# Reordering and re-pacing the projection stream that runs beside the four attention groups

A Trainium2 kernel in Tile, reviewed for correctness before it was run.

## The reference

~~~python
import math
import jax
import jax.numpy as jnp
from jax import lax
import numpy as np
D_MODEL = 1024
BATCH = 1
SEQ = 512
DEPTH = 1
HG_HEADS = 8
HG_DK = 128
HG_DV = 128
HG_WIDTH = HG_HEADS * HG_DK
HG_VWIDTH = HG_HEADS * HG_DV
HG_CHUNK = 64
NSA_HEADS = 16
NSA_KV = 4
NSA_GROUP = NSA_HEADS // NSA_KV
NSA_DH = 64
NSA_WIDTH = NSA_HEADS * NSA_DH
NSA_KVW = NSA_KV * NSA_DH
CMP_LEN = 32
CMP_STRIDE = 16
CMP_HIDDEN = 256
SEL_BLOCK = 64
SEL_TOPK = 16
WINDOW = 512
Q_BLOCK = 64
ROPE_THETA = 500000.0
ROPE_DIM = NSA_DH // 4
D_FF = 4 * D_MODEL
PLE_DIM = 256
EPS = 1e-6
NEG = -1e30
IN_SIZES = [HG_WIDTH, HG_WIDTH, HG_VWIDTH, HG_VWIDTH,
            NSA_WIDTH, 6 * NSA_KVW, 3 * NSA_HEADS,
            D_MODEL, D_MODEL]
N_IN = int(sum(IN_SIZES))
SPLIT_POINTS = [int(v) for v in np.cumsum(IN_SIZES)[:-1]]
kernel_name = "hybrid_hgrn2_nsa_sandwich_block"
def rms_norm(x, w):
    xf = x.astype(jnp.float32)
    y = xf * lax.rsqrt(jnp.mean(xf * xf, axis=-1, keepdims=True) + EPS)
    return y.astype(x.dtype) * w
def masked_softmax(s, mask):
    s = jnp.where(mask, s.astype(jnp.float32), NEG)
    pr = jax.nn.softmax(s, axis=-1)
    return jnp.where(mask, pr, 0.0)
def rope_tables(T):
    half = ROPE_DIM // 2
    inv = jnp.asarray(ROPE_THETA ** (-np.arange(half) * 2.0 / ROPE_DIM), jnp.float32)
    ang = jnp.arange(T, dtype=jnp.float32)[:, None] * inv[None, :]
    return jnp.cos(ang), jnp.sin(ang)
def apply_partial_rope(x, cos, sin):
    half = ROPE_DIM // 2
    extra = x.ndim - 3
    shp = (cos.shape[0],) + (1,) * extra + (half,)
    c = cos.reshape(shp).astype(x.dtype)
    s = sin.reshape(shp).astype(x.dtype)
    x1 = x[..., :half]
    x2 = x[..., half:ROPE_DIM]
    rest = x[..., ROPE_DIM:]
    return jnp.concatenate([x1 * c - x2 * s, x2 * c + x1 * s, rest], axis=-1)
def hgrn2_mixer(q, f_pre, i_in, g, lb, gnorm_w):
    B, T, _ = q.shape
    n = T // HG_CHUNK
    f32 = jnp.float32
    qf = jax.nn.silu(q.astype(f32)) * (HG_DK ** -0.5)
    forget = lb + (1.0 - lb) * jax.nn.sigmoid(f_pre.astype(f32))
    k = 1.0 - forget
    logf = jnp.log(forget)
    def heads(t, d):
        return t.reshape(B, n, HG_CHUNK, HG_HEADS, d).transpose(1, 0, 3, 2, 4)
    qc, kc, lc = heads(qf, HG_DK), heads(k, HG_DK), heads(logf, HG_DK)
    vc = heads(i_in.astype(f32), HG_DV)
    causal = jnp.tril(jnp.ones((HG_CHUNK, HG_CHUNK), dtype=bool))
    def step(S, inp):
        qj, kj, vj, lj = inp
        b = jnp.cumsum(lj, axis=2)
        o_inter = jnp.einsum('bhtk,bhkv->bhtv', qj * jnp.exp(b), S)
        rel = b[:, :, :, None, :] - b[:, :, None, :, :]
        decay = jnp.exp(jnp.where(causal[:, :, None], rel, -jnp.inf))
        A = jnp.einsum('bhtk,bhsk,bhtsk->bhts', qj, kj, decay)
        o = o_inter + jnp.einsum('bhts,bhsv->bhtv', A, vj)
        b_last = b[:, :, -1:, :]
        S = jnp.exp(b_last[:, :, 0, :, None]) * S + jnp.einsum(
            'bhsk,bhsv->bhkv', kj * jnp.exp(b_last - b), vj)
        return S, o
    S0 = jnp.zeros((B, HG_HEADS, HG_DK, HG_DV), f32)
    _, o = lax.scan(step, S0, (qc, kc, vc, lc))
    o = o.transpose(1, 0, 3, 2, 4).reshape(B, T, HG_HEADS, HG_DV)
    gh = g.astype(f32).reshape(B, T, HG_HEADS, HG_DV)
    o = rms_norm(o, gnorm_w.astype(f32)) * jax.nn.silu(gh)
    return o.reshape(B, T, HG_VWIDTH).astype(q.dtype)
def nsa_mixer(q, kc, vc, ks, vs, kw, vw, gates, pe_k, pe_v, wk1, wk2, wv1, wv2):
    B, T, _ = q.shape
    G, R, Dh = NSA_KV, NSA_GROUP, NSA_DH
    scale = Dh ** -0.5
    cos, sin = rope_tables(T)
    q = q.reshape(B, T, G, R, Dh) * scale
    q_rot = apply_partial_rope(q, cos, sin)
    kvh = lambda t: t.reshape(B, T, G, Dh)
    ks = apply_partial_rope(kvh(ks), cos, sin)
    kw = apply_partial_rope(kvh(kw), cos, sin)
    n_cmp = (T - CMP_LEN) // CMP_STRIDE + 1
    blk_idx = np.arange(n_cmp)[:, None] * CMP_STRIDE + np.arange(CMP_LEN)[None, :]
    cmp_end = blk_idx[:, -1]
    def compress(t, pe, w1, w2):
        blocks = kvh(t)[:, blk_idx] + pe[:, None, :]
        flat = blocks.transpose(0, 1, 3, 2, 4).reshape(B, n_cmp, G, CMP_LEN * Dh)
        out = jax.nn.gelu(flat @ w1) @ w2
        return out.transpose(0, 2, 1, 3)
    k_cmp = compress(kc, pe_k, wk1, wk2)
    v_cmp = compress(vc, pe_v, wv1, wv2)
    n_sel = T // SEL_BLOCK
    top = min(SEL_TOPK, n_sel)
    sel_start = np.arange(n_sel) * SEL_BLOCK
    overlap = jnp.asarray(((blk_idx[:, :1] < sel_start[None, :] + SEL_BLOCK)
                           & (cmp_end[:, None] >= sel_start[None, :])).astype(np.float32))
    ks_blocks = ks.transpose(0, 2, 1, 3).reshape(B, G, n_sel, SEL_BLOCK * Dh)
    vs_blocks = kvh(vs).transpose(0, 2, 1, 3).reshape(B, G, n_sel, SEL_BLOCK * Dh)
    sel_ids = jnp.arange(n_sel)
    pad = ((0, 0), (0, 0), (WINDOW, 0), (0, 0))
    kw_pad = jnp.pad(kw.transpose(0, 2, 1, 3), pad)
    vw_pad = jnp.pad(kvh(vw).transpose(0, 2, 1, 3), pad)
    q_all = q.transpose(0, 2, 3, 1, 4)
    qr_all = q_rot.transpose(0, 2, 3, 1, 4)
    def block(c):
        s0 = c * Q_BLOCK
        t_pos = s0 + jnp.arange(Q_BLOCK)
        qb = lax.dynamic_slice_in_dim(q_all, s0, Q_BLOCK, axis=3)
        qr = lax.dynamic_slice_in_dim(qr_all, s0, Q_BLOCK, axis=3)
        s = jnp.einsum('bgrqd,bgnd->bgrqn', qb, k_cmp)
        p_cmp = masked_softmax(s, cmp_end[None, :] <= t_pos[:, None])
        o_cmp = jnp.einsum('bgrqn,bgnd->bgrqd', p_cmp, v_cmp)
        imp = jnp.einsum('bgrqn,ns->bgqs', p_cmp, overlap)
        cur = t_pos // SEL_BLOCK
        forced = ((sel_ids[None, :] == 0) | (sel_ids[None, :] == cur[:, None])
                  | (sel_ids[None, :] == cur[:, None] - 1))
        causal_blk = sel_ids[None, :] * SEL_BLOCK <= t_pos[:, None]
        imp = jnp.where(forced, jnp.inf, imp)
        imp = jnp.where(causal_blk, imp, -jnp.inf)
        _, idx = lax.top_k(imp, top)
        flat_idx = idx.reshape(B, G, Q_BLOCK * top, 1)
        kg = jnp.take_along_axis(ks_blocks, flat_idx, axis=2).reshape(
            B, G, Q_BLOCK, top * SEL_BLOCK, Dh)
        vg = jnp.take_along_axis(vs_blocks, flat_idx, axis=2).reshape(
            B, G, Q_BLOCK, top * SEL_BLOCK, Dh)
        key_pos = (idx[..., None] * SEL_BLOCK + jnp.arange(SEL_BLOCK)).reshape(
            B, G, Q_BLOCK, top * SEL_BLOCK)
        m_sel = (key_pos <= t_pos[None, None, :, None])[:, :, None]
        s = jnp.einsum('bgrqd,bgqkd->bgrqk', qr, kg)
        o_sel = jnp.einsum('bgrqk,bgqkd->bgrqd', masked_softmax(s, m_sel), vg)
        kwb = lax.dynamic_slice_in_dim(kw_pad, s0, WINDOW + Q_BLOCK, axis=2)
        vwb = lax.dynamic_slice_in_dim(vw_pad, s0, WINDOW + Q_BLOCK, axis=2)
        wpos = s0 - WINDOW + jnp.arange(WINDOW + Q_BLOCK)
        diff = t_pos[:, None] - wpos[None, :]
        m_win = (diff >= 0) & (diff < WINDOW) & (wpos[None, :] >= 0)
        s = jnp.einsum('bgrqd,bgkd->bgrqk', qr, kwb)
        o_win = jnp.einsum('bgrqk,bgkd->bgrqd', masked_softmax(s, m_win), vwb)
        return o_cmp, o_sel, o_win
    o_cmp, o_sel, o_win = lax.map(block, jnp.arange(T // Q_BLOCK))
    to_bthd = lambda o: o.transpose(1, 0, 4, 2, 3, 5).reshape(B, T, NSA_HEADS, Dh)
    gt = jax.nn.sigmoid(gates.astype(jnp.float32)).reshape(B, T, 3, NSA_HEADS, 1)
    out = (gt[:, :, 0] * to_bthd(o_cmp) + gt[:, :, 1] * to_bthd(o_sel)
           + gt[:, :, 2] * to_bthd(o_win))
    return out.reshape(B, T, NSA_WIDTH).astype(q.dtype)
def setup_inputs(seed: int = 0) -> dict:
    key = jax.random.key(seed)
    k = jax.random.split(key, 24)
    f32 = jnp.float32
    nrm = lambda kk, shape, sc: jax.random.normal(kk, shape, f32) * sc
    gain = lambda kk, n: 1.0 + 0.05 * jax.random.normal(kk, (DEPTH, n), f32)
    return {
        "x": nrm(k[0], (BATCH, SEQ, D_MODEL), 1.0),
        "p": nrm(k[1], (DEPTH, BATCH, SEQ, PLE_DIM), 1.0),
        "w_in": nrm(k[2], (DEPTH, D_MODEL, N_IN), D_MODEL ** -0.5),
        "w_branch_a": nrm(k[3], (DEPTH, HG_VWIDTH, D_MODEL), HG_VWIDTH ** -0.5),
        "w_branch_b": nrm(k[4], (DEPTH, NSA_WIDTH, D_MODEL), NSA_WIDTH ** -0.5),
        "w_out": nrm(k[5], (DEPTH, D_MODEL, D_MODEL), D_MODEL ** -0.5),
        "norm_pre_mix": gain(k[6], D_MODEL),
        "norm_post_mix": gain(k[7], D_MODEL),
        "norm_pre_mlp": gain(k[8], D_MODEL),
        "norm_post_mlp": gain(k[9], D_MODEL),
        "hg_lb_logits": nrm(k[10], (DEPTH + 1, HG_WIDTH), 0.5),
        "hg_gnorm": gain(k[11], HG_DV),
        "cmp_pe_k": nrm(k[12], (DEPTH, CMP_LEN, NSA_DH), 0.1),
        "cmp_pe_v": nrm(k[13], (DEPTH, CMP_LEN, NSA_DH), 0.1),
        "cmp_wk1": nrm(k[14], (DEPTH, CMP_LEN * NSA_DH, CMP_HIDDEN), (CMP_LEN * NSA_DH) ** -0.5),
        "cmp_wk2": nrm(k[15], (DEPTH, CMP_HIDDEN, NSA_DH), CMP_HIDDEN ** -0.5),
        "cmp_wv1": nrm(k[16], (DEPTH, CMP_LEN * NSA_DH, CMP_HIDDEN), (CMP_LEN * NSA_DH) ** -0.5),
        "cmp_wv2": nrm(k[17], (DEPTH, CMP_HIDDEN, NSA_DH), CMP_HIDDEN ** -0.5),
        "w_up": nrm(k[18], (DEPTH, D_MODEL, D_FF), D_MODEL ** -0.5),
        "w_down": nrm(k[19], (DEPTH, D_FF, D_MODEL), D_FF ** -0.5),
        "w_ple": nrm(k[20], (DEPTH, PLE_DIM, D_MODEL), PLE_DIM ** -0.5),
        "w_ple_gate": nrm(k[21], (DEPTH, D_MODEL, D_MODEL), D_MODEL ** -0.5),
        "norm_ple": gain(k[22], D_MODEL),
    }
def reference(x, p, w_in, w_branch_a, w_branch_b, w_out, norm_pre_mix, norm_post_mix,
              norm_pre_mlp, norm_post_mlp, hg_lb_logits, hg_gnorm, cmp_pe_k, cmp_pe_v,
              cmp_wk1, cmp_wk2, cmp_wv1, cmp_wv2, w_up, w_down, w_ple, w_ple_gate,
              norm_ple):
    lower_bounds = jnp.cumsum(jax.nn.softmax(hg_lb_logits.astype(jnp.float32), axis=0), axis=0)
    h = x
    for i in range(DEPTH):
        u = rms_norm(h, norm_pre_mix[i])
        proj = u @ w_in[i]
        hq, hf, hi, hg, nq, nkv, ngate, ga, gb = jnp.split(proj, SPLIT_POINTS, axis=-1)
        kc, vc, ks, vs, kw, vw = jnp.split(nkv, 6, axis=-1)
        y_a = hgrn2_mixer(hq, hf, hi, hg, lower_bounds[i], hg_gnorm[i])
        y_b = nsa_mixer(nq, kc, vc, ks, vs, kw, vw, ngate, cmp_pe_k[i], cmp_pe_v[i],
                        cmp_wk1[i], cmp_wk2[i], cmp_wv1[i], cmp_wv2[i])
        merged = (jax.nn.sigmoid(ga) * (y_a @ w_branch_a[i])
                  + jax.nn.sigmoid(gb) * (y_b @ w_branch_b[i]))
        h = h + rms_norm(merged @ w_out[i], norm_post_mix[i])
        v = rms_norm(h, norm_pre_mlp[i])
        ff = jnp.square(jax.nn.relu(v @ w_up[i])) @ w_down[i]
        h = h + rms_norm(ff, norm_post_mlp[i])
        e = (p[i] @ w_ple[i]) * jax.nn.sigmoid(h @ w_ple_gate[i])
        h = h + rms_norm(e, norm_ple[i])
    return h
_drawn_inputs = setup_inputs
def setup_inputs(seed=0):
    import zlib
    import numpy as np
    out = dict(_drawn_inputs(seed))
    spreads = {}
    factors = {'cmp_pe_k': 8.0}
    for name, (base, spread) in spreads.items():
        noise = np.random.default_rng([zlib.crc32(name.encode()), seed]).standard_normal(out[name].shape)
        drawn = base * np.exp(spread * noise) if base else spread * noise
        out[name] = jnp.asarray(drawn.astype(out[name].dtype))
    for name, factor in factors.items():
        out[name] = (out[name] * factor).astype(out[name].dtype)
    return out
~~~

## The kernel before

This version passed the check below.

Parts that the change does not touch are left out, as marked.

~~~python
from contextlib import ExitStack
import concourse.bass as bass
import concourse.tile as tile
from concourse import mybir
from concourse._compat import with_exitstack
FT = mybir.dt.float32
FR = mybir.dt.float32r
BF = mybir.dt.bfloat16
U8 = mybir.dt.uint8
AF = mybir.ActivationFunctionType
OP = mybir.AluOpType
AX = mybir.AxisListType
PSUM = bass.MemoryType.PSUM
DRAM = bass.MemoryType.DRAM
T = 512
D = 1024
NT = 4
NK = 8
EPS = 1e-6
HG = 8
C_KC, C_VC, C_KS, C_VS, C_KW, C_VW = (5120 + 256 * i for i in range(6))
C_NQ, C_GATE, C_GA, C_GB = 4096, 6656, 6704, 7728
@with_exitstack
def hybrid_layer(ctx: ExitStack, tc: tile.TileContext, x, p, w_in, w_branch_a, w_branch_b, w_out,
# ... lines 25 to 34 left out
    const = ctx.enter_context(tc.tile_pool(name="const", bufs=1))
    wpool = [tc.alloc_tile_pool(name="wts", bufs=3, side="right")]
    scr = ctx.enter_context(tc.tile_pool(name="scr", bufs=1, space=DRAM))
# ... lines 38 to 41 left out
    ident = const.tile([128, 128], FT, name="ident")
    identr = const.tile([128, 128], FR, name="identr")
    half = const.tile([128, 4], FT, name="half")
# ... lines 45 to 53 left out
    def behind(m, first, why):
        tc.add_manual_dep(m.ins, first.ins.name, mybir.DependencyInfo(
            mybir.DependencyClass.NoSync, mybir.DependencyReason.DATA), reason=why)
    def mark(m, w=1.0):
        marks.append((m.ins, w + (marks[-1][1] if marks else 0.0)))
    def spread(scale=1.0):
        n = len(rec)
        for i, ins in enumerate(rec):
            pos = i / n * scale * marks[-1][1] if marks else 0
            after = next((a for a, w in marks if w >= pos), None)
            if after is not None and i:
                tc.add_manual_dep(ins, after.name, mybir.DependencyInfo(
# ... lines 66 to 68 left out
    def mm3(ps, lh, ll, rh, rl, first, last):
        rec.append(pe.matmul(ps, lh, rh, start=first, stop=False).ins)
        pe.matmul(ps, lh, rl, start=False, stop=False)
        pe.matmul(ps, ll, rh, start=False, stop=last)
# ... lines 73 to 75 left out
    RAWS, PAIRS = (2, 4), (3, 3, 4)
# ... lines 77 to 80 left out
    def raw_tile():
        i, pl = w_pool("raw")
        return pl.tile([128, 1024], FT, name="raw", tag="raw", bufs=RAWS[i])
    lows = []
    def pair_of(src, a, b):
        i, pl = w_pool("pair")
        hi, lo = (pl.tile([128, 1024], FR, name=n, tag=n, bufs=PAIRS[i])[:, :a * b].rearrange(
            "p (a b) -> p a b", a=a) for n in ("whi", "wlo"))
        lows.append(w_split[0](hi, lo, src))
        return hi, lo
    def weights(parts, shape):
# ... lines 92 to 98 left out
    def job_t(w, c0, mov, psp, m=128):
        hi, lo = w_simple(w, 0, NK, c0, m)
        ps = psp.tile([128, 512], FT, name="ps", tag="main")
# ... lines 102 to 104 left out
    def job_n(chunks, stat, psp, evac):
        for t in range(NT):
            ps = psp.tile([128, 512], FT, name="ps", tag="main")
            s = slice(t * 128, t * 128 + 128)
            k = 0
            for hi, lo in chunks:
                o = ps[:, :hi.shape[2]]
                for i in range(hi.shape[1]):
                    rec.append(pe.matmul(o, stat[0][:, k, s], hi[:, i], start=(k == 0), stop=False).ins)
                    pe.matmul(o, stat[0][:, k, s], lo[:, i], start=False, stop=False)
                    pe.matmul(o, stat[1][:, k, s], hi[:, i], start=False, stop=(k == NK - 1))
                    k += 1
            evac(t, o)
    def n_chunks(w, cols, rows=(4, 4), k=0):
        res = []
        for nk in rows:
            parts, c = [], 0
            for c0, n in cols:
                parts.append((k_rows(w, k * 128, nk, c0, n), (0, 128), (0, nk), (c, c + n)))
                c += n
            res.append(weights(parts, (nk, c)))
            k += nk
        return res
    def rstd(dst, ss, eps, pool_):
        m = pool_.tile(list(ss.shape), FT, name="ms", tag="ms")
        dve.tensor_scalar(m, ss, 1.0 / D, eps, op0=OP.mult, op1=OP.add)
        pool.tensor_tensor(dst, m, half[:, :ss.shape[1]], op=OP.pow)
    def transpose4(psp, srcs, tag="tr"):
        ps = psp.tile([128, 512], FT, name="tr", tag=tag)
# ... lines 134 to 136 left out
    ut_pool = tc.alloc_tile_pool(name="ut", reuse_waits="tile", bufs=1)
    uh = ut_pool.tile([128, NK, 512], FR, name="uh")
    ul = ut_pool.tile([128, NK, 512], FR, name="ul")
    mainp = tc.alloc_tile_pool(name="mainp", reuse_waits="tile", bufs=2, space=PSUM)
    with tc.tile_pool(name="pre", reuse_waits="tile", bufs=2) as pre, \
            tc.tile_pool(name="prep", reuse_waits="tile", bufs=2, space=PSUM) as prep:
        xs = [pre.tile([128, D], FT, name="xt", bufs=4) for _ in range(NT)]
        wrow = pre.tile([1, D], FT, name="wrow", bufs=1)
        ones = pre.tile([1, 128], FT, name="ones", bufs=1)
# ... lines 146 to 153 left out
        wps = prep.tile([128, D], FT, name="wps", bufs=1)
# ... lines 155 to 157 left out
        for t in range(NT):
            sq = pre.tile([128, D], FT, name="sq")
            ss = pre.tile([128, 1], FT, name="ss")
            rs = pre.tile([128, 1], FT, name="rs")
            act.activation(sq, xs[t], AF.Square, accum_out=ss)
            rstd(rs, ss, EPS, pre)
            un = pre.tile([128, D], FT, name="un")
            for g in range(2):
                c = slice(g * 512, g * 512 + 512)
                m = dve.scalar_tensor_tensor(un[:, c], xs[t][:, c], rs, wps[:, c], op0=OP.mult, op1=OP.mult)
                if t == 0 and g == 1:
                    for low in lows:
                        behind(low, m, "norm first")
# ... lines 171 to 173 left out
    gA_d = scr.tile([8, 128, 512], FT, name="gA_d")
    gB_d = scr.tile([8, 128, 512], FT, name="gB_d")
    yh_d = scr.tile([128, 8, 512], FT, name="yh_d")
    yl_d = scr.tile([128, 8, 512], FT, name="yl_d")
    def gate_tanh(c0, dst, pl, m0, m1):
        for m in range(m0, m1):
            pb = job_t(w_in, c0 + m * 128, (uh, ul), mainp)
            tg = pl.tile([128, 512], FT, name="gt", tag="gt")
            act.activation(tg, pb, AF.Tanh, scale=0.5)
            act.dma_start(dst[m], tg)
    ns_keep = tc.alloc_tile_pool(name="nsk", reuse_waits="tile", bufs=1, side="right")
    bd = ns_keep.tile([128, 4, 64], FT, name="bd")
    pool.memset(bd, 0.0)
    vch = ns_keep.tile([128, 2, 4, 128], FR, name="vch")
    pool.memset(vch.bitcast(FT), 0.0)
    gate = ns_keep.tile([128, NT, 48], FT, name="gate")
    cmask = ns_keep.tile([128, NT, 32], FT, name="cmask")
    sp.dma_start(cmask, c_cmask.rearrange("(t p) n -> p t n", p=128))
    valid = ns_keep.tile([128, NT], FT, name="valid")
    dve.memset(valid, 1.0)
    dve.tensor_scalar(valid[:, 0:1], cmask[:, 0, 0:1], 0.0, None, op0=OP.is_equal)
    rope = ns_keep.tile([128, NT, 32], FT, name="rope")
    sp.dma_start(rope, c_rope.rearrange("(t p) n -> p t n", p=128))
    causal = ns_keep.tile([128, 128], FR, name="causal")
    cf = ns_keep.tile([128, 128], FT, name="cf")
    sp.dma_start(cf, c_causal)
    dve.tensor_copy(causal, cf)
    hgc = tc.alloc_tile_pool(name="hgc", bufs=1)
    cp = tc.alloc_tile_pool(name="cp", reuse_waits="tile", bufs=1)
    prp = tc.alloc_tile_pool(name="prp", reuse_waits="tile", bufs=2, space=PSUM)
    def main_ps():
        return mainp.tile([128, 512], FT, name="ps", tag="main")
    def cmp_ps():
        return prp.tile([128, 512], FT, name="cps", tag="cp")
    pets = []
    for b in range(2):
        pet = cp.tile([128, 16], FT, name=f"pet{b}")
        pen = cp.tile([16, 128], FT, name="pen")
# ... lines 212 to 214 left out
        act.copy(pet, pp[:, :16])
        pets.append(pet)
    def cmp_load(b):
        kcd = [cp.tile([128, 512], FT, name=f"kcd{g}", bufs=2) for g in range(4)]
# ... lines 219 to 225 left out
    def cmp_core(b, kcd):
        pet = pets[b]
        ph = cmp_ps()
        for a in range(2):
            xh = cp.tile([128, 8, 4, 32], FR, name="xh", bufs=2)
            xl = cp.tile([128, 8, 4, 32], FR, name="xl", bufs=2)
            for g in range(4):
                xf = cp.tile([128, 8, 32], FT, name="xf", bufs=2)
                pool.memset(xf[:, :, 31:32], 0.0)
                kv = kcd[g].rearrange("p (n j two) -> p j n two", j=8, two=2)
                dve.tensor_add(xf[:, :, 0:31], kv[:, :, a:a + 31, 0],
                               pet[:, 8 * a:8 * a + 8, None].to_broadcast([128, 8, 31]))
                split(xh[:, :, g], xl[:, :, g], xf)
            for c in range(2):
                hi, lo = w_simple(cmp_w1[b], (2 * a + c) * 512, 4, 0, 256)
                for k in range(4):
                    J = 4 * c + k
                    mm3(ph[:, :256], xh[:, J].rearrange("p g n -> p (g n)"),
                        xl[:, J].rearrange("p g n -> p (g n)"), hi[:, k], lo[:, k],
                        a == 0 and J == 0, a == 1 and J == 7)
        return ph
    def cmp_out(b, ph):
        hx = cp.tile([128, 256], FT, name="hx")
        act.copy(hx, ph[:, :256])
        ht = cp.tile([128, 256], FT, name="ht")
# ... lines 251 to 258 left out
        hT = cp.tile([128, 2, 128], FT, name="hT")
        act.copy(hT, pt[:, :256].rearrange("p (a b) -> p a b", a=2))
        w2 = cp.tile([128, 2, 128], FT, name="w2")
# ... lines 262 to 272 left out
        else:
# ... lines 274 to 277 left out
            vc = cp.tile([32, 4, 64], FT, name="vc")
# ... lines 279 to 283 left out
    ns = tc.alloc_tile_pool(name="ns", reuse_waits="tile", bufs=2, side="right")
    def rope_apply(xn, t, H):
# ... lines 286 to 288 left out
        a = ns.tile([128, H, 16], FT, name="ra", tag=f"ra{H}")
        b = ns.tile([128, H, 16], FT, name="rb", tag=f"rb{H}")
# ... lines 291 to 296 left out
    def tr_r(srcs):
        ps = trp[0].tile([128, 512], FR, name="trr", tag=trp[1])
# ... lines 299 to 302 left out
    def after(m):
        tc.add_manual_dep(m.ins, marks[-1][0].name, mybir.DependencyInfo(
            mybir.DependencyClass.NoSync, mybir.DependencyReason.DATA), reason="stream")
    def stream_n(chunks, evac, ahead):
        for t in range(NT):
            ps = mainp.tile([128, 512], FT, name="ps", tag="main")
            s = slice(t * 128, t * 128 + 128)
            k = 0
            for c, (hi, lo) in enumerate(chunks):
                o = ps[:, :hi.shape[2]]
                for i in range(hi.shape[1]):
# ... lines 314 to 318 left out
                    yield 1
                ahead(t == 3 and c + 1)
            evac(t, o)
    def stream_t(pair, evac, ahead):
        ps = mainp.tile([128, 512], FT, name="ps", tag="main")
# ... lines 324 to 332 left out
    def kv_job(pr, ck, cv, kdst, vdst, chunks=None, stream=None):
        KH, KL, V = [], [], vdst
        st = ns.tile([128, 2, NT, 2, 128], FR, name="stage", bufs=STAGES)
        hn, ln = st[:, 0], st[:, 1]
        def evac(t, ps):
            kn = ns.tile([128, 2, 64], FT, name="knat")
# ... lines 339 to 351 left out
        def keys():
            for j in range(2):
                for src, dst, e in ((hn, KH, 0), (ln, KL, 1)):
# ... lines 355 to 358 left out
                    else:
                        dve.tensor_copy(kt, ps)
                    dst.append(kt)
                    yield True
        return (KH, KL, V), keys(), evac
# ... lines 364 to 367 left out
    def q_main(g, stream=False):
        qsn = ns.tile([128, NT, 4, 128], FR, name="stage", bufs=STAGES)
        qn = ns.tile([128, NT, 256], FT, name="qn", bufs=1)
        def evac(t, ps):
            act.activation(qn[:, t], ps[:, :256], AF.Copy, scale=0.125)
            if g == 0:
                act.activation(gate[:, t], ps[:, 256:304], AF.Tanh, scale=0.5)
                dve.tensor_scalar(gate[:, t], gate[:, t], 1.0, None, op0=OP.add)
                dve.tensor_scalar(gate[:, t, 0:16], gate[:, t, 0:16], valid[:, t:t + 1], None, op0=OP.mult)
            q4 = qn[:, t].rearrange("p (h d) -> p h d", h=4)
            ra = rope_apply(q4, t, 4)
            act.copy(qsn[:, t, :, 0:16], ra)
            act.copy(qsn[:, t, :, 16:64], q4[:, :, 16:64])
            dve.tensor_sub(qsn[:, t, :, 64:80], ra, qsn[:, t, :, 0:16])
            dve.tensor_sub(qsn[:, t, :, 80:128], q4[:, :, 16:64], qsn[:, t, :, 16:64])
        cols = [(C_NQ + g * 256, 256)]
        if stream:
            return qsn, qn, evac
        job_n(n_chunks(w_in, cols) if g else n_chunks(w_in, cols + [(C_GATE, 48)], (3, 3, 2)),
              (uh, ul), mainp, evac)
        return qsn, qn
    def q_rest(qsn, qn, qs, qt):
        qs += [ns.tile([128, 512], FR, name="qs", tag="qs", bufs=8) for _ in range(4)]
        for h in range(4):
            ps = tr_r([qsn[:, t, h] for t in range(NT)])
            if h % 2:
                act.copy(qs[h], ps.bitcast(FT))
# ... lines 395 to 397 left out
        for i in range(2):
            ps = trp[0].tile([128, 512], FT, name="trq", tag=trp[1])
            for t in range(NT):
                m = pe.transpose(ps[:, t * 128:t * 128 + 128], qn[:, t, i * 128:i * 128 + 128], ident)
            mark(m)
            qq = ns.tile([128, 512], FT, name="qt", bufs=2)
            act.copy(qq, ps)
            qt.append(qq)
            yield True
    def cmp_soft(g, qt):
        pc = trp[0].tile([128, 512], FT, name="pc", tag=trp[1])
# ... lines 409 to 413 left out
        sc = ns.tile([128, NT, 4, 32], FT, name="sc", bufs=1)
# ... lines 415 to 417 left out
        mx = ns.tile([128, 16], FT, name="cmx")
# ... lines 419 to 421 left out
        sm = ns.tile([128, 16], FT, name="csm")
        dve.tensor_reduce(sm, s3, axis=AX.X, op=OP.add)
        rc = ns.tile([128, 16], FT, name="crc")
        dve.reciprocal(rc, sm)
        dve.tensor_mul(rc.rearrange("p (t h) -> p t h", t=4), rc.rearrange("p (t h) -> p t h", t=4),
                       gate[:, :, 4 * g:4 * g + 4])
        pool.tensor_mul(s3, s3, rc[:, :, None].to_broadcast([128, 16, 32]))
        return sc
    def cmp_probs(sc, chl):
        for t in range(NT):
            pct = trp[0].tile([128, 512], FT, name="pct", tag=trp[1])
# ... lines 433 to 435 left out
            if t % 2 == 0:
                chl.append(ns.tile([128, 512], FR, name="chl", bufs=4))
# ... lines 438 to 440 left out
            yield True
    def queries(g, qm, qs, chl):
        qt = []
        yield from q_rest(*qm, qs, qt)
# ... lines 445 to 447 left out
    def attend(g, qs, chl, kvs):
        P2, j = divmod(g, 2)
        def scores(t, br):
            KH, KL, V = kvs[br]
            q, nk = slice(t * 128, t * 128 + 128), (t + 1) * 128
            Ps, sums = [], at.tile([128, 4], FT, name="sums", bufs=4)
            nm = at.tile([128, 4], FT, name="nm", bufs=3)
            n = max(1, 512 // nk)
            for h0 in range(0, 4, n):
                bank = nsp.tile([128, 512], FT, name="ps_s", tag="sc")
                ps = bank[:, :n * nk].rearrange("p (h k) -> p h k", h=n)
                for i in range(n):
                    for K in (KH, KL):
                        pe.matmul(ps[:, i], qs[h0 + i][:, q], K[j][:, :nk], start=(i == 0 and K is KH),
                                  stop=False, skip_group_check=True)
                mark(pe.matmul(ps[:, :, nk - 128:nk], identr, causal[:, None, :].to_broadcast([128, n, 128]),
                               start=False, stop=True, skip_group_check=True), n * nk / 512)
                dve.tensor_reduce(nm[:, h0:h0 + n], ps, axis=AX.X, op=OP.max, negate=True)
                for i in range(n):
                    h = h0 + i
                    pt = at.tile([128, 512], FT, name="P", bufs=8)
                    act.activation(pt[:, :nk], ps[:, i], AF.Exp, bias=nm[:, h:h + 1],
                                   accum_out=sums[:, h:h + 1])
                    Ps.append(pt)
            r = at.tile([128, 4], FT, name="r", bufs=4)
            dve.reciprocal(r, sums)
            gi = 16 * (br + 1) + 4 * g
            gs = gate[:, t, gi:gi + 4]
            dve.tensor_scalar(r[:, 3:4], r[:, 3:4], gs[:, 3:4], None, op0=OP.mult)
            for h in range(4):
# ... lines 478 to 483 left out
        def values(t, br, Ps, py):
            V = kvs[br][2]
            for kt in range(t + 1):
                ps = transpose4(nsp, [Ps[h][:, kt * 128:kt * 128 + 128] for h in range(4)])
                hi = at.tile([128, 512], FR, name="pth")
                lo = at.tile([128, 512], FR, name="ptl")
                split(hi, lo, ps)
                pe.matmul(py, V[j][:, kt], hi, start=(br == 0 and kt == 0), stop=False)
                mark(pe.matmul(py, V[j][:, kt], lo, start=False, stop=False), 1.0)
                yield True
        def store(t, py):
            q = slice(t * 128, t * 128 + 128)
            a, b = slice(j * 64, j * 64 + 64), slice(64 - j * 64, 128 - j * 64)
            tmp = at.tile([128, 512], FT, name="ytmp", bufs=1)
            act.activation(tmp[a], py[b], AF.Copy, scale=0.5)
            dve.scalar_tensor_tensor(tmp[a], py[a], 0.5, tmp[a], op0=OP.mult, op1=OP.add)
            yh = at.tile([128, 512], FR, name="yh", bufs=1)
# ... lines 501 to 507 left out
        pend = scores(*steps[0])
        yield True
        for i, (t, br) in enumerate(steps):
            nxt = scores(*steps[i + 1]) if i + 1 < len(steps) else None
            if br == 0:
                py = nsp.tile([128, 512], FT, name="py", tag="py")
            units = values(t, br, pend, py)
            pend = nxt
            for kt in range(t + 1):
                next(units)
                if br and kt == t:
                    pe.matmul(py, vch[:, t % 2, g], chl[t // 2], start=False, stop=True)
                    store(t, py)
                yield True
    def ks_tiles():
        return [[ns.tile([128, 512], FR, name="kt", bufs=8) for _ in range(4)] for _ in range(2)]
    def kv_tiles(pl):
        return ([[pl.tile([128, 512], FR, name="kt", bufs=8) for _ in range(4)] for _ in range(2)],
                [[pl.tile([128, 4, 128], FR, name="V", bufs=4) for _ in range(2)] for _ in range(2)])
    kv_dst = [kv_tiles(ns)]
    STAGES = 2
    def kv(pr, br, chunks=None, stream=None):
        return kv_job(pr, (C_KS, C_KW)[br], (C_VS, C_VW)[br], kv_dst[pr][0][br], kv_dst[pr][1][br], chunks, stream)
    gp = tc.alloc_tile_pool(name="gp", reuse_waits="tile", bufs=2)
    k0, keys, _ = kv(0, 0, first_chunks)
    whole(keys)
    kcd = cmp_load(0)
    lbl = cp.tile([16, 128], FT, name="lbl")
    sp.dma_start(lbl, hg_lb_logits.rearrange("l (h c) -> (l h) c", c=128))
    lbp = cmp_ps()
    pe.transpose(lbp[:, :16], lbl, ident[:16, :16])
    lbt = cp.tile([128, 16], FT, name="lbt")
    dve.tensor_copy(lbt, lbp[:, :16])
    lbd = cp.tile([128, 8], FT, name="lbd")
    dve.tensor_sub(lbd, lbt[:, 0:8], lbt[:, 8:16])
    act.activation(lbd, lbd, AF.Tanh, scale=0.5)
    lba = hgc.tile([128, 8], FT, name="lba")
    lbb = hgc.tile([128, 8], FT, name="lbb")
    lbn = hgc.tile([128, 8], FT, name="lbn")
    dve.tensor_scalar(lba, lbd, -0.25, 0.25, op0=OP.mult, op1=OP.add)
    dve.tensor_scalar(lbb, lbd, 0.25, 0.75, op0=OP.mult, op1=OP.add)
    dve.tensor_scalar(lbn, lba, -1.0, None, op0=OP.mult)
    masks = hgc.tile([128, 576], U8, name="masks")
    maskf = cp.tile([128, 576], FT, name="maskf")
    sp.dma_start(maskf, c_masks)
    dve.tensor_copy(masks, maskf)
    gnr = hgc.tile([128, 128], FT, name="gnr")
    sp.dma_start(gnr, row_bcast(hg_gnorm, 128))
    dve.tensor_scalar(gnr, gnr, 0.5, None, op0=OP.mult)
    vcd = cmp_load(1)
    k1, keys, _ = kv(0, 1)
    whole(keys)
    ph = cmp_core(0, kcd)
    q0, qt0, c0 = [], [], []
    whole(q_rest(*q_main(0), q0, qt0))
    gate_tanh(C_GB, gB_d, gp, 0, 1)
    cmp_out(0, ph)
    ph = cmp_core(1, vcd)
    sc0 = cmp_soft(0, qt0)
    cmp_out(1, ph)
    whole(cmp_probs(sc0, c0))
    gate_tanh(C_GB, gB_d, gp, 1, 2)
    gate_tanh(C_GB, gB_d, gp, 2, 3)
    gp.release()
    cp.release()
    prp.release()
    kv2 = tc.alloc_tile_pool(name="kv2", reuse_waits="tile", bufs=1)
    kv_dst.append(kv_tiles(kv2))
    trp[:] = [mainp, "main"]
    nsp = tc.alloc_tile_pool(name="nsp", reuse_waits="tile", bufs=2, space=PSUM)
    at = gp = tc.alloc_tile_pool(name="at", reuse_waits="tile", bufs=2, side="right")
    w_split[0] = split_by_transfer
    rec.clear()
    jobs = [("q", 1), ("kv", 0), ("q", 2), ("kv", 1), ("gate", C_GB, gB_d, 3), ("q", 3)]
    jobs += [("gate", C_GB, gB_d, m) for m in range(4, 8)] + [("gate", C_GA, gA_d, m) for m in range(3)]
    def chunk_list(job):
        if job[0] == "gate":
            return [lambda: w_simple(w_in, 0, NK, job[1] + job[3] * 128, 128)]
        cols = [(C_NQ + job[1] * 256, 256)]
        if job[0] == "kv":
            cols = [((C_KS, C_KW)[job[1]] + 128, 128), ((C_VS, C_VW)[job[1]] + 128, 128)]
        return [lambda k=k: n_chunks(w_in, cols, (4,), k)[0] for k in (0, 4)]
    todo = [(i, f) for i, job in enumerate(jobs) for f in chunk_list(job)]
    ready = {i: [] for i in range(len(jobs))}
    live = [0]
    def prepare():
        while todo and live[0] < 3:
            i, f = todo.pop(0)
            ready[i].append(f())
            live[0] += 1
    def ahead(done):
        if done:
            live[0] -= 1
        prepare()
    pieces, kb = [], [None, None]
    group = {0: (q0, c0)}
    def main_stream():
        for i, job in enumerate(jobs):
            if job[0] == "gate":
                def evac(ps, job=job):
                    tg = gp.tile([128, 512], FT, name="gt", tag="gt")
                    act.activation(tg, ps, AF.Tanh, scale=0.5)
                    act.dma_start(job[2][job[3]], tg)
                yield from stream_t(ready[i][0], evac, ahead)
            elif job[0] == "kv":
                kb[job[1]], keys, evac = kv(1, job[1], stream=True)
                yield from stream_n(ready[i], evac, ahead)
                pieces.insert(0, keys)
            else:
                qsn, qn, evac = q_main(job[1], True)
                yield from stream_n(ready[i], evac, ahead)
                group[job[1]] = [], []
                pieces.append(queries(job[1], (qsn, qn), *group[job[1]]))
    total, used, n = 288, [0], [0]
    stream = main_stream()
    def units(a, count):
        for _ in range(count):
            next(a)
            n[0] += 1
            while pieces:
                if next(pieces[0], None):
                    break
                pieces.pop(0)
            while used[0] < total * n[0] / 80:
                w = next(stream, None)
                if w is None:
                    break
                used[0] += w
    marks.clear()
    prepare()
    a = attend(0, *group[0], (k0, k1))
    next(a)
    for g in range(4):
        units(a, 17)
        nxt = None
        if g < 3:
            nxt = attend(g + 1, *group[g + 1], (k0, k1) if g == 0 else kb)
            next(nxt)
        units(a, 3)
        a = nxt
    whole(stream)
    rec.clear()
    marks.clear()
    w_split[0] = split
    kv2.release()
    at.release()
    nsp.release()
    ns.release()
    ns_keep.release()
    yb_hi = tc.alloc_tile_pool(name="ybh", reuse_waits="tile", bufs=1, side="right")
    ybh = yb_hi.tile([128, 8, 512], FR, name="ybh", tag="yh")
    yt_pool = tc.alloc_tile_pool(name="yt", reuse_waits="tile", bufs=1, side="right")
    yah = yt_pool.tile([128, 8, 512], FR, name="yah")
    yal = yt_pool.tile([128, 8, 512], FR, name="yal")
    hg = tc.alloc_tile_pool(name="hg", reuse_waits="tile", bufs=2)
    hgp = tc.alloc_tile_pool(name="hgp", reuse_waits="tile", bufs=2, space=PSUM)
    ATs = []
    for i in range(2):
        at = hg.tile([128, 4, 128], FT, name=f"at{i}", bufs=1)
        pool.memset(at, 0.0)
        ATs.append(at)
    def second(ap, b):
        return ap.rearrange("p (c n two b) -> p c n two b", c=4, two=2, b=b)[:, :, :, 1, :]
    def hgrn_main(pr):
        v = hg.tile([128, NT, 256], FT, name="v")
        job_n(n_chunks(w_in, [(2048 + pr * 256, 256)]), (uh, ul), mainp,
              lambda t, ps: act.copy(v[:, t], ps))
        g2 = hg.tile([128, NT, 256], FT, name="g2")
        def evac_g(t, ps):
            tg = hg.tile([128, 256], FT, name="tg")
            act.activation(tg, ps, AF.Tanh, scale=0.5)
            dve.scalar_tensor_tensor(tg, tg, 1.0, ps, op0=OP.add, op1=OP.mult)
            pool.tensor_mul(g2[:, t].rearrange("p (j c) -> p j c", j=2),
                            tg.rearrange("p (j c) -> p j c", j=2),
                            gnr[:, None, :].to_broadcast([128, 2, 128]))
        job_n(n_chunks(w_in, [(3072 + pr * 256, 256)]), (uh, ul), mainp, evac_g)
        heads = []
        for j in range(2):
            h = 2 * pr + j
            pf = job_t(w_in, 1024 + h * 128, (uh, ul), mainp)
            th = hg.tile([128, 512], FT, name="th")
            act.activation(th, pf, AF.Tanh, scale=0.5)
            f = hg.tile([128, 512], FT, name="f", bufs=4)
            dve.tensor_scalar(f, th, lba[:, h:h + 1], lbb[:, h:h + 1], op0=OP.mult, op1=OP.add)
            ks = hg.tile([128, 512], FT, name="ks", bufs=4)
            dve.tensor_scalar(ks, th, lbn[:, h:h + 1], lba[:, h:h + 1], op0=OP.mult, op1=OP.add)
            pq = job_t(w_in, h * 128, (uh, ul), mainp)
            tq = hg.tile([128, 512], FT, name="tq")
            act.activation(tq, pq, AF.Tanh, scale=0.5)
            qa = hg.tile([128, 4, 192], FT, name="qa", bufs=4)
            q0 = qa[:, :, 0:128]
            dve.scalar_tensor_tensor(q0, tq.rearrange("p (c t) -> p c t", c=4), 1.0,
                                     pq.rearrange("p (c t) -> p c t", c=4), op0=OP.add, op1=OP.mult)
            qp = hg.tile([128, 512], FT, name="qp", bufs=4)
            pool.tensor_mul(qp.rearrange("p (c t) -> p c t", c=4), q0,
                            f.rearrange("p (c t) -> p c t", c=4))
            act.copy(qa[:, :, 128:192].rearrange("p c (n b) -> p c n b", b=1), second(qp, 1))
            heads.append((f, ks, qa, qp))
        return heads, v, g2
    def hgrn_head(h, f, ks, qa, qp, v, g2):
        j = h % 2
        at = ATs[j]
        def products(mov):
            ps = hgp.tile([128, 4, 256], FT, name="lev", tag="lev", bufs=2)
# ... lines 712 to 740 left out
        tot = hg.tile([128, 256], FT, name="tot1")
        dve.tensor_mul(tot, tv[:, :, 0], tv[:, :, 1])
        yield True
        for b in (2, 8, 32):
            n = 128 // b
            mov = hg.tile([128, 4, 192], FT, name="mov", bufs=3)
# ... lines 747 to 759 left out
            sf = hg.tile([128, n, 3], FT, name=f"sf{b}")
# ... lines 761 to 763 left out
            nt = hg.tile([128, n], FT, name=f"tot{b}")
# ... lines 765 to 772 left out
        pk = hgp.tile([128, 512], FT, name="pk", tag="misc")
# ... lines 774 to 776 left out
        kn = hg.tile([128, 384], FT, name="kn", bufs=1)
        act.copy(kn, pk[:, :384])
        vj = v[:, :, j * 128:(j + 1) * 128]
        pu = hgp.tile([128, 512], FT, name="pu", tag="misc")
# ... lines 781 to 785 left out
        S = hg.tile([128, 3, 128], FT, name="S")
# ... lines 787 to 790 left out
        po = hgp.tile([128, 512], FT, name="po", tag="misc")
# ... lines 792 to 798 left out
        sq = hg.tile([128, 512], FT, name="hsq", bufs=1)
        act.activation(sq, po, AF.Square)
        ss = hg.tile([128, 4], FT, name="ss")
        dve.tensor_reduce(ss, sq.rearrange("p (c d) -> p c d", c=4), axis=AX.X, op=OP.add)
        ms = hg.tile([128, 4], FT, name="hms")
        dve.tensor_scalar(ms, ss, 1.0 / 128, EPS * 512.0, op0=OP.mult, op1=OP.add)
        rs = hg.tile([128, 4], FT, name="hrs")
        pool.tensor_tensor(rs, ms, half, op=OP.pow)
        yield True
        y = hg.tile([128, 4, 128], FT, name="y", bufs=1)
# ... lines 809 to 814 left out
    for pr in range(4):
# ... lines 816 to 821 left out
        live = [hgrn_head(2 * pr + j, *heads[j], v, g2) for j in range(2)]
        while live:
            live = [g for g in live if next(g, None) is not None]
    gate_tanh(C_GA, gA_d, hg, 3, 8)
    spread(1)
    hgp.release()
# ... lines 828 to 830 left out
    hpool = tc.alloc_tile_pool(name="hp", reuse_waits="tile", bufs=1)
    facc = hpool.tile([128, NT, D], FT, name="facc")
    h1_d = scr.tile([NT, 128, D], FT, name="h1_d")
    pw_d = scr.tile([NT, 128, D], FT, name="pw_d")
    wty = tc.alloc_tile_pool(name="wty", reuse_waits="tile", bufs=3)
    mg = tc.alloc_tile_pool(name="mg", reuse_waits="tile", bufs=1)
    mgh = mg.tile([128, 8, 512], FR, name="mgh")
    mgl = mg.tile([128, 8, 512], FR, name="mgl")
    yb_pool = tc.alloc_tile_pool(name="yb", reuse_waits="tile", bufs=1)
    ybl = yb_pool.tile([128, 8, 512], FR, name="ybl", tag="yl")
# ... lines 841 to 844 left out
    with tc.tile_pool(name="mm", reuse_waits="tile", bufs=2, side="right") as mm:
# ... lines 846 to 850 left out
        ahead = [weights_a(m) for m in range(2)]
        ahead.append(weights_b(0))
        wpool.append(wty)
        turn["raw"], turn["pair"] = [0, 1, 1], [0, 1]
        for k in range(8):
            sp.dma_start(ybl[:, k].bitcast(FT), yl_d[:, k])
        gated = {}
        for br, m in steps:
            g = mm.tile([128, 512], FT, name="tab"[:1] + "ab"[br], bufs=4 if br == 0 else 2)
            pool.dma_start(g, (gA_d, gB_d)[br][m])
            w = ahead.pop(0) if ahead else (weights_a, weights_b)[br](m)
            ps = mainp.tile([128, 512], FT, name="ps", tag="main")
            y = ((yah, yal), (ybh, ybl))[br]
# ... lines 864 to 875 left out
    tp = ctx.enter_context(tc.tile_pool(name="tp", reuse_waits="tile", bufs=2, space=PSUM))
    af = tc.alloc_tile_pool(name="af", reuse_waits="tile", bufs=1, side="right")
    A11, A12, S3, A22 = (tuple(m[:, k:k + 4, c:c + 256] for m in (mgh, mgl))
                         for c in (0, 256) for k in (0, 4))
    S1, S2, S4 = (tuple(af.tile([128, 4, 256], FR, name=f"{n}{e}") for e in "hl")
                  for n in ("s1", "s2", "s4"))
    formed = []
    def row(pool_, w, name, r=None):
        r = pool_.tile([128, D], FT, name=name, bufs=1) if r is None else r
# ... lines 885 to 893 left out
    def rows_of(ch, stat, nk, c, t, evac, n0=0, n1=512):
        ps = tp.tile([128, 512], FT, name="acc", tag="acc", bufs=3)[:, n0:n1]
# ... lines 896 to 909 left out
    def sumsq(pl, src, dst):
        sq = pl.tile([128, 512], FT, name="sqs", bufs=1)
        act.activation(sq, src, AF.Square, accum_out=dst)
    def rms(pl, ss, eps, n=2):
        b = pl.tile([128, 1], FT, name="rsa")
        r = pl.tile([128, 1], FT, name="rsr")
        dve.tensor_scalar(b, ss[:, 0:1], 1.0 / D, eps, op0=OP.mult, op1=OP.add)
        for i in range(1, n):
            a, b = b, pl.tile([128, 1], FT, name="rsb", bufs=3)
# ... lines 919 to 925 left out
    with tc.tile_pool(name="wo", reuse_waits="tile", bufs=2, side="right") as wo:
        pn = wo.tile([128, D], FT, name="xt").rearrange("p (t c) -> p t c", t=NT)
        sp.dma_start(pn, p.rearrange("(t q) c -> q t c", q=128))
        pth = wo.tile([128, 2, 512], FR, name="pth", bufs=1)
        ptl = wo.tile([128, 2, 512], FR, name="ptl", bufs=1)
# ... lines 931 to 935 left out
        sss = [wo.tile([128, 2], FT, name="ssz", bufs=4) for _ in range(NT)]
        def evac_o(c, t, ps):
# ... lines 938 to 942 left out
            xt = wo.tile([128, D], FT, name="xt")
            pool.dma_start(xt, x[t * 128:(t + 1) * 128])
            residual(wo, halves(facc[:, t]), sss[t], 4 * EPS, xt, xt)
            s2 = wo.tile([128, 2], FT, name="ssh")
# ... lines 947 to 954 left out
        def to_forms(vn, t):
# ... lines 956 to 977 left out
            dve.tensor_sub(g1, g1, g0)
            formed.append(into(S4, g1))
        wtz = tc.alloc_tile_pool(name="wtz", reuse_waits="tile", bufs=4, side="right")
        wpool.append(wtz)
        cols = [half_cols(w_out, NK, 0)]
        turn["pair"] = [2]
        cols.append(half_cols(w_out, NK, 1))
        turn["pair"] = [0, 1]
        for t in range(NT):
            for c in range(2):
                rows_of(cols[c], (mgh, mgl), NK, c, t, evac_o)
        outs = [wtz.tile([128, D], FR, name="whi", tag="whi", bufs=4).bitcast(FT) for _ in range(NT)]
# ... lines 990 to 995 left out
    ff = tc.alloc_tile_pool(name="ff", reuse_waits="tile", bufs=2)
    w_post2 = row(ff, norm_post_mlp, "w_post2")
    ssf = [ff.tile([128, 2], FT, name=f"ssf{t}", bufs=1) for t in range(NT)]
    fbuf = {}
    def product(ps, wt, form, first, last=False):
        for c in range(2):
            for k in range(4):
                f, e = first and c == 0 and k == 0, last and k == 3
                cs = slice(c * 128, c * 128 + 128)
                for n, (l, r) in enumerate(((wt[0], form[0]), (wt[0], form[1]), (wt[1], form[0]))):
                    pe.matmul(ps[:, c], l[:, k, cs], r[:, k], start=f and n == 0,
                              stop=e and n == 2, skip_group_check=True)
    def finish(src, g, ch, th):
        r = ff.tile([128, 2, 256], FT, name="r")
# ... lines 1010 to 1013 left out
    def up_group(g):
        fbuf[g] = [ff.tile([128, 4, 512], FR, name=f"f{e}") for e in "hl"]
# ... lines 1016 to 1019 left out
        def bank(tag, bufs):
            return tp.tile([128, 512], FT, name=tag, tag=tag, bufs=bufs).rearrange(
                "p (c t) -> p c t", c=2)
        def side(src):
            d = ff.tile([128, 2, 256], FT, name="side", bufs=4)
# ... lines 1025 to 1027 left out
        X = bank("up", 3)
# ... lines 1029 to 1032 left out
        Z = bank("tr", 2)
# ... lines 1034 to 1045 left out
        Y = bank("up", 3)
# ... lines 1047 to 1064 left out
    def up_to(g):
        while done.get(g) != 3:
            i, n = steps.pop(0)
            next(groups[i])
            done[i] = n
    def down(qd, evac):
        w = w_down[qd * 1024:(qd + 1) * 1024]
        for c in range(2):
            ch = [w_simple(w, kk * 128, 2, c * 512, 512) for kk in range(0, NK, 2)]
            for t in range(NT):
                ps = tp.tile([128, 512], FT, name="acc", tag="acc", bufs=3)
# ... lines 1076 to 1094 left out
    endp = tc.alloc_tile_pool(name="endp", reuse_waits="tile", bufs=1, side="right")
    vh2, vl2 = mgh, mgl
    pw = endp.tile([128, NT, D], FT, name="pw")
    w_pl = row(endp, norm_ple, "w_pl")
    def evac_d3(c, t, ps):
# ... lines 1100 to 1103 left out
        if c == 1:
            h1 = endp.tile([128, D], FT, name="h1", bufs=2)
# ... lines 1106 to 1110 left out
    sse = [ff.tile([128, 3], FT, name="sse", bufs=4) for _ in range(NT)]
    down(3, evac_d3)
    rest = ff.tile([128, 4, 512], FT, name="rest", tag="fh")
    tgs = ff.tile([128, 4, 512], FT, name="tgs", tag="fl")
    def evac_e(c, t, ps, n0=0, n1=512):
# ... lines 1116 to 1119 left out
        dve.scalar_tensor_tensor(d, tg, 1.0, d, op0=OP.add, op1=OP.mult)
        piece = len(pieces[t])
        act.activation(junk[:, :n1 - n0], d, AF.Square, accum_out=sse[t][:, piece:piece + 1])
        z = d if c == 0 else rest[:, 2 * (t % 2) + 1, n0:n1]
        dve.tensor_mul(z, d, w_pl[:, o:o + n1 - n0])
        pieces[t].append((o, z))
        if o + n1 - n0 < D:
            return
        r = rms(ff, sse[t], 4 * EPS, len(pieces[t]))
        for o, zz in pieces[t]:
            n = zz.shape[1]
            oo = rest[:, 2 * (t % 2) + o // 512, o % 512:o % 512 + n]
            dve.scalar_tensor_tensor(oo, zz, r, facc[:, t, o:o + n], op0=OP.mult, op1=OP.add)
            (act if o else sp).dma_start(out[t * 128:(t + 1) * 128, o:o + n], oo)
    junk = ff.tile([128, 512], FT, name="sqs", bufs=1)
    pieces = [[] for _ in range(NT)]
    for c in range(2):
        ch = half_cols(w_ple_gate, NK, c)
        for t in range(NT):
            cuts = (0, 256, 512) if c and t == NT - 1 else (0, 512)
            for n0, n1 in zip(cuts, cuts[1:]):
                rows_of(ch, (vh2, vl2), NK, c, t,
# ... lines 1142 to 1148 left out
_INS = ['x', 'p', 'w_in', 'w_branch_a', 'w_branch_b', 'w_out', 'norm_pre_mix', 'norm_post_mix',
# ... lines 1150 to 1173 left out
def kernel(**inputs):
# ... lines 1175 to 1181 left out
    for name, a in [(n, inputs[n]) for n in _INS] + list(_constants().items()):
        a = _np.ascontiguousarray(a)
        arrays[f"in_{name}_dram"] = a
        args.append(nc.dram_tensor(f"in_{name}_dram", a.shape, _mybir.dt.from_np(a.dtype), kind="ExternalInput").ap())
    args.append(nc.dram_tensor("out_0_dram", (1, T, D), _mybir.dt.float32, kind="ExternalOutput").ap())
# ... lines 1187 to 1191 left out
~~~

## The change

The change brings the last query projection forward, so all five row-major projections (160 work units) run first and the eight gate projections (128 units) follow. The stream is paced at 4.8 units per attention step until about step 33, then more slowly, so that it ends at step 80. Each group's query transposes and compressed-attention pieces are held in `later` until attention step 20·(g−1), when the `qs` and `chl` slots of the group two back are no longer in use.

~~~diff
--- before.py
+++ after.py
@@ -577,10 +577,10 @@
     nsp = tc.alloc_tile_pool(name="nsp", reuse_waits="tile", bufs=2, space=PSUM)
     at = gp = tc.alloc_tile_pool(name="at", reuse_waits="tile", bufs=2, side="right")
     w_split[0] = split_by_transfer
     rec.clear()
-    jobs = [("q", 1), ("kv", 0), ("q", 2), ("kv", 1), ("gate", C_GB, gB_d, 3), ("q", 3)]
-    jobs += [("gate", C_GB, gB_d, m) for m in range(4, 8)] + [("gate", C_GA, gA_d, m) for m in range(3)]
+    jobs = [("q", 1), ("kv", 0), ("q", 2), ("kv", 1), ("q", 3)]
+    jobs += [("gate", C_GB, gB_d, m) for m in range(3, 8)] + [("gate", C_GA, gA_d, m) for m in range(3)]
     def chunk_list(job):
         if job[0] == "gate":
             return [lambda: w_simple(w_in, 0, NK, job[1] + job[3] * 128, 128)]
         cols = [(C_NQ + job[1] * 256, 256)]
@@ -616,20 +616,22 @@
             else:
                 qsn, qn, evac = q_main(job[1], True)
                 yield from stream_n(ready[i], evac, ahead)
                 group[job[1]] = [], []
-                pieces.append(queries(job[1], (qsn, qn), *group[job[1]]))
-    total, used, n = 288, [0], [0]
+                later.append((20 * (job[1] - 1), queries(job[1], (qsn, qn), *group[job[1]])))
+    used, n, later = [0], [0], []
     stream = main_stream()
     def units(a, count):
         for _ in range(count):
             next(a)
             n[0] += 1
+            while later and later[0][0] <= n[0]:
+                pieces.append(later.pop(0)[1])
             while pieces:
                 if next(pieces[0], None):
                     break
                 pieces.pop(0)
-            while used[0] < total * n[0] / 80:
+            while used[0] < min(4.8 * n[0], 160 + 128 * (n[0] - 33) / 47):
                 w = next(stream, None)
                 if w is None:
                     break
                 used[0] += w
~~~

## The check

The check is the build for the chip, then a run in the instruction-level simulator with its race detector on. The run must end, and the outputs must be finite and agree with the reference within bounds. The ways it can end:

A. it passes
B. a data race: two accesses to the same memory (SBUF, PSUM or DRAM) that nothing orders, a PSUM bank conflict among them
C. a semaphore race: a wait that different increments can meet, or an increment or clear that is not ordered with a wait and can change what the wait sees
D. deadlock or hang: instructions wait on each other for ever, whether the build finds the cycle, the simulator stops, or the run times out
E. NaN or inf turns up in an output or on the way
F. wrong values: finite, but they differ from the reference by more than the check allows
G. a read of memory that was never written or still holds another tile's data, or an access out of bounds
H. the build refuses the kernel: no space, an operand or instruction that the hardware rules do not allow, or a check of the builder such as low-precision accumulation
I. the chip stops the program with an error

## The review, before the run

The change moves instructions in program order and leaves the arithmetic alone. The main risk is a tile whose first write now comes before the last read of the tile holding its slot.

**Counts.** `stream_n` yields 1 per K row, so 4·8 = 32 per job. q1, kv0, q2, kv1 and q3 take calls 1–32, 33–64, 65–96, 97–128 and 129–160. A job's last `evac` and its hand-over run in the following call: 33, 65, 97, 129, 161. Up to n=33 the stream stops at ceil(4.8n): 34 at n=7, 68 at 14, 101 at 21, 130 at 27, 140 at 29, 154 at 32.

**Pieces.** One runs per unit, before the stream. A `queries` generator has four `qs` yields and two `qt` yields. It then appears to have one after `cmp_soft` (hidden lines), and four from `cmp_probs`. `keys` yields four times and jumps the queue through `pieces.insert(0, keys)`.
- q1 is queued at n=7: `qs` at 8–11, `qt` at 12–13, softmax at 14. The kv0 keys run at 15–18, then probs at 19–22.
- q2 is queued at n=21: `qs` at 23–26, first `qt` at 27. kv1 finishes in call 129, also at n=27, so its keys take 28–31. The second `qt` piece falls to n=32.

**Found safe.**
- `qs`, 8 slots: q2 first writes at n=23, after group 0 ends at 20. q3 first writes at n=40, after group 1's last scores.
- `chl`: group 1 reads `chl[0]` at n=22; both halves are written at 19 and 20. Group 2 writes its own after group 0's last read.
- `stage`, 2 slots: q2 first writes at n=16 (q1 read by 11), kv1 at n=22 (kv0 read by 18), q3 at n=29 (q2 read by 26).
- `kb` and the pair-1 keys are complete by n=31; `attend(2)` starts after n=37.
- Weights: `live[0] < 3` still gives each job both chunks at its first row. Gates need one.
- `later` is bound before the first `next(stream)`. The 288 units still end at n=80, and `whole(stream)` drains the rest.
- The stream's manual NoSync edges point to earlier marks and cannot form a cycle alone. Tile derives data ordering and bank ordering. Values and dtypes are unchanged.

**Least trusted: `qn = ns.tile([128, NT, 256], FT, name="qn", bufs=1)`.** One slot serves every query job. q3's first write to it is `act.activation(qn[:, t], ps[:, :256], AF.Copy, scale=0.125)` for t=0, in call 137 at n=29. q2's `qn` is still read by the second `pe.transpose(ps[:, t * 128:t * 128 + 128], qn[:, t, i * 128:i * 128 + 128], ident)` loop at n=32. The slot is not freed until that read, which the code issues later.

Late issue alone would be only a wait, but the transpose needs PSUM from the same two-slot `main` tag (`trp[:] = [mainp, "main"]`). From call 129 at n=27 the first writes of that tag are: q3 row 0, key 0, key 1, q3 row 1, key 2, key 3, q3 row 2, then q2's second `trq`.

Row 0 keeps its bank, because its evacuation must write the blocked `qn`. Keys 0 and 1 pass through the other bank. Row 1 then takes that bank and sticks for the same reason. Key 2 finds no bank, and the `trq` that would free `qn` stands behind it. That closes a cycle over slots, which the scheduler should report at build.

The old order was clear: q2's `qt` pieces ran at n=32–33, the kv1 keys came at 37–40, and gate 3 stood before q3. The old trace also fits the assumed yields, since `chl[0]` was complete at n=18 and read at 22.

**Remaining doubt.** If the hidden lines of `queries` have no yield after `cmp_soft`, q2's second `qt` piece falls at n=27 and the build goes through. Three hidden lines fit softmax, yield, probs.

A 0.15, B 0.01, C 0.01, D 0.77, E 0.005, F 0.01, G 0.02, H 0.02, I 0.005.

Forecast: D

## The result

The version deadlocked.

~~~text
DeadlockException: Deadlock detected!
Tile whi_3504 (needed by I-3506, InstTensorCopy from kernel.py::50) is waiting for a slot of tag 'whi' (without tag= or offset=, a tile's tag is its name) of pool 'wts' (bufs=3); all of that tag's slots are held by whi_2722, whi_3082, whi_3157.
Tile raw_3688 (needed by I-3689, InstDMACopy from kernel.py::95) is waiting for a slot of tag 'raw' (without tag= or offset=, a tile's tag is its name) of pool 'wts' (bufs=2); all of that tag's slots are held by raw_3502, raw_3540.
Tile qn_3178 (needed by I-3238, InstActivation from kernel.py::372) is waiting for a slot of tag 'qn' (without tag= or offset=, a tile's tag is its name) of pool 'ns' (bufs=1); all of that tag's slots are held by qn_2388.
Tile trr_3310 (needed by I-3311, InstMatmult from kernel.py::300) is waiting for a slot of tag 'main' of pool 'mainp' (bufs=2); all of that tag's slots are held by ps_3179, ps_3249.
Tile py_4073 (needed by I-4083, InstMatmult from kernel.py::491) is waiting for a slot of tag 'py' (without tag= or offset=, a tile's tag is its name) of pool 'nsp' (bufs=2); all of that tag's slots are held by py_3763, py_3878.
Tile pth_4125 (needed by I-4127, InstTensorCopy from kernel.py::47) is waiting for a slot of tag 'pth' (without tag= or offset=, a tile's tag is its name) of pool 'at' (bufs=2); all of that tag's slots are held by pth_4079, pth_4104.
Tile tr_4203 (needed by I-4204, InstMatmult from kernel.py::135) is waiting for a slot of tag 'tr' (without tag= or offset=, a tile's tag is its name) of pool 'nsp' (bufs=2); all of that tag's slots are held by tr_4120, tr_4179.
Tile P_4258 (needed by I-4259, InstActivation from kernel.py::469) is waiting for a slot of tag 'P' (without tag= or offset=, a tile's tag is its name) of pool 'at' (bufs=8); all of that tag's slots are held by P_4043, P_4050, P_4057, P_4064, P_4149, P_4156, P_4163, P_4170.
Tile ps_s_4267 (needed by I-4268, InstMatmult from kernel.py::461) is waiting for a slot of tag 'sc' of pool 'nsp' (bufs=2); all of that tag's slots are held by ps_s_4253, ps_s_4260.
If the tiles on a line above must be live at the same time, raise bufs= for their tag or give some of them another tag.
  line 1189, in kernel: with _tile.TileContext(nc, schedule_with_timeline_sim=True) as tc:
~~~

## The repair

A later version passed the same check. Against the failing version:

~~~diff
--- before.py
+++ after.py
@@ -606,32 +606,32 @@
             if job[0] == "gate":
                 def evac(ps, job=job):
                     tg = gp.tile([128, 512], FT, name="gt", tag="gt")
                     act.activation(tg, ps, AF.Tanh, scale=0.5)
                     act.dma_start(job[2][job[3]], tg)
                 yield from stream_t(ready[i][0], evac, ahead)
             elif job[0] == "kv":
                 kb[job[1]], keys, evac = kv(1, job[1], stream=True)
                 yield from stream_n(ready[i], evac, ahead)
-                pieces.insert(0, keys)
+                pieces.append(keys)
             else:
                 qsn, qn, evac = q_main(job[1], True)
                 yield from stream_n(ready[i], evac, ahead)
                 group[job[1]] = [], []
                 later.append((20 * (job[1] - 1), queries(job[1], (qsn, qn), *group[job[1]])))
     used, n, later = [0], [0], []
     stream = main_stream()
     def units(a, count):
         for _ in range(count):
             next(a)
             n[0] += 1
             while later and later[0][0] <= n[0]:
-                pieces.append(later.pop(0)[1])
+                pieces.insert(0, later.pop(0)[1])
             while pieces:
                 if next(pieces[0], None):
                     break
                 pieces.pop(0)
             while used[0] < min(4.8 * n[0], 160 + 128 * (n[0] - 33) / 47):
                 w = next(stream, None)
                 if w is None:
                     break
                 used[0] += w
~~~

## Which parts matter

Each of these was run through the same check:

- only the part of the repair at lines 615 to 615 (from `pieces.insert(0, keys)`) of the failing version: passed the check
- only the part of the repair at lines 628 to 628 (from `pieces.append(later.pop(0)[1])`) of the failing version: deadlocked, as before

## Why

The fault is an order in the instruction stream, made by three things together. `jobs` now puts `("q", 3)` directly after `("kv", 1)`. The pacing is faster. `pieces.insert(0, keys)` lets the kv1 keys jump ahead of the rest of group 2's query pieces.

The single slot is `qn = ns.tile([128, NT, 256], FT, name="qn", bufs=1)`. Each of the five row-major jobs takes 32 calls, and the stream has made ceil(4.8n) calls after step n, up to about step 33.

- q1's pieces start at n=8 and the kv0 keys take n=15–18. With one yield between softmax and probs, q1's probs take n=19–22.
- q2 finishes in call 97, at n=21. `later` hands it over at n=22, and its `qs` pieces run at n=23–26.
- q2's first `trq` piece runs at n=27.
- Call 129, also at n=27, ends kv1, inserts its four keys in front and opens q3's row 0. The keys take n=28–31.
- Call 137, at n=29, holds q3's first write to `qn` and opens row 1.
- q2's second `trq` piece, the last reader of the old `qn`, comes at n=32.

In code order, then, the waiter (q3's activation at n=29) stands before the holder's last read (n=32). That read needs a slot of the two-slot `main` tag, whose first writes run: row 0, key 0, key 1, row 1, key 2, key 3, row 2, `trq`.

The message matches. `qn_3178` and `ps_3179` are adjacent allocations, as `q_main` followed by the first row of `stream_n` gives. I-3238 is the activation that evacuates row 0, and it waits for `qn_2388`. By the count these are q3's and q2's tiles. `ps_3179` and `ps_3249` are rows 0 and 1; both evacuations write the blocked `qn`. `trr_3310` is then key 2, and q2's `trq` stands behind it.

The weight lines of the message (`whi`, `raw`) fit a stopped stream. The `py` line fits group 2, whose closing matmul needs the `chl` that q2 has not produced. These look like consequences and were not separated by a run.

The repair that counts is `pieces.append(keys)`, which passed alone. With it q1's probs run at n=15–18 and the kv0 keys at n=19–22. q2's `qs` pieces stay at n=23–26 and its two `trq` pieces fall at n=27 and n=28. Every read of q2's `qn` then precedes q3's first write at n=29. This cures the cycle by reordering, with one step to spare.

Changing `pieces.append(later.pop(0)[1])` to `insert(0, ...)` is not needed, and alone it deadlocked. Its message is not printed. By the same count it brings q2's second `trq` to n=27, which clears `qn`. It also pushes q1's last `cmp_probs` piece behind q2's `cmp_soft`, and `sc` too has `bufs=1`, so a different cycle is likely. The evidence does not settle that.

The counts rest on hidden yields; the observed deadlock agrees with one yield after `cmp_soft`.

## On a chip

The build stopped with `DeadlockException`, so no program was made and nothing reached a chip. If waits in this cycle were emitted as they stand, the engines would wait on each other for ever; this rests on the cycle in the code and on the Trainium skill's "Debugging Trainium Hangs", which names unsatisfiable dependencies as a cause of hangs.

## The review in hindsight

The forecast D was right, and the predicted cycle is the one reported. The deciding step was to set q3's first `qn` write (n=29) against q2's second `trq` read (n=32), and then to list the first writes of tag `main` between them. "Key 2 finds no bank, and the `trq` that would free `qn` stands behind it" is the line of the message for `trr_3310`, with `ps_3179` and `ps_3249` as the two holders. Noticing that the late read alone "would be only a wait" and looking for the second shared resource is what turned a suspicion into a cycle.

One wording is loose: "q2 is queued at n=21". Call 97 at n=21 only puts it in `later`; the `while later` loop has already run for that step, so it enters `pieces` at n=22. The later steps are unaffected: the piece of step 21 had already run, so n=22 was the earliest step either way, and q1's last probs piece occupies it. The review also named the hidden yield after `cmp_soft` as what the forecast hung on, and the result agrees with that yield.

## What to carry to other kernels

When jobs are reordered or re-paced around a single-slot tile, place the next tile's first write and the old tile's last read in code order. If the read comes later, check whether it needs a slot of another tag that the blocked work already holds; two tags crossing that way can make a cycle, as they did here, where the blocked rows held every slot of `main`. A queue that lets new pieces jump ahead (`insert(0, ...)`) can delay such a last read by as many steps as it inserts. Try each repair line alone: here one of the two was enough and the other alone still deadlocked.
